# Windowed attention, bidirectional state-space mixer and gated feed-forward layers with adaptive modulation

A Trainium2 kernel in Tile, and a series of changes to it. Each change is traced through the code, then its result is given.

The kernel runs a two-layer block on 512 latent rows and 256 context rows, held as six tiles of 128 partitions. Layer 0 normalises and modulates the rows, forms keys, values and queries with `mm3`, which multiplies high and low float32r parts in three matmuls, and applies attention with a per-head sink term. Layer 1 runs a state-space mixer in eight groups, and each layer ends in a gated feed-forward part. Tiles come from pools opened and closed in a stack, so a later pool can use the room of a closed one. The scheduler derives its data waits from reads and writes of tiles, and a tile's release depends on all of its accessors.

## The inputs

The reference program's inputs, by name, type and shape:

~~~text
x: float32 [1, 512, 1024]
c: float32 [1, 1024]
ctx: float32 [1, 256, 1024]
c_ctx: float32 [1024]
ada_w: float32 [2, 1024, 6144]
ada_b: float32 [2, 6144]
norm_mix_g: float32 [2, 1024]
norm_ffn_g: float32 [2, 1024]
attn_w_qkv: float32 [1, 1024, 1536]
attn_w_o: float32 [1, 1024, 1024]
attn_sinks: float32 [1, 16]
ssm_w_in: float32 [1, 1024, 6208]
ssm_conv_w: float32 [1, 3, 4096]
ssm_conv_b: float32 [1, 4096]
ssm_dt_bias: float32 [1, 2, 32]
ssm_A_log: float32 [1, 2, 32]
ssm_D: float32 [1, 32]
ssm_norm_g: float32 [1, 2048]
ssm_w_out: float32 [1, 2048, 1024]
ffn_w_gate: float32 [2, 1024, 2816]
ffn_w_up: float32 [2, 1024, 2816]
ffn_w_down: float32 [2, 2816, 1024]
final_norm_g: float32 [1024]
~~~

## The kernel

This version passes the check below. Parts that the changes do not touch are left out, as marked.

~~~python
from contextlib import ExitStack
import numpy as np
import concourse.bass as bass
import concourse.tile as tile
from concourse import mybir
from concourse._compat import with_exitstack
F32 = mybir.dt.float32
F32R = mybir.dt.float32r
AF = mybir.ActivationFunctionType
ALU = mybir.AluOpType
AX = mybir.AxisListType
PSUM = bass.MemoryType.PSUM
P = 128
D = 1024
KT = D // P
L = 512
NL = L // P
C = 256
NC_ = C // P
NT = NL + NC_
NEG = -1e30
EPS = 1e-6
DFF = 2816
MFF = DFF // P
DIN = 2048
G = 8
# ... lines 27 to 45 left out
class Weights:
    def __init__(self, nc, raw):
        self.nc, self.raw, self.pools = nc, raw, []
        self.n = self.at = 0
    def slot(self):
        pool, tag = self.pools[self.at // 2 % len(self.pools)], ("whi", "wlo")[self.at % 2]
        self.at += 1
        return pool.tile([P, 1024], F32R, tag=tag, name=f"w{self.at}")
    def load(self, ap):
        t = self.raw.tile([P, 1024], F32, tag="raw", name=f"raw{self.n}")
# ... lines 56 to 60 left out
    def split(self, ap, gain=None, eng=None):
# ... lines 62 to 69 left out
        else:
            m = n // ap.shape[1]
            for i in range(ap.shape[1]):
                sl = slice(i * m, (i + 1) * m)
                g = gain[:, i:i + 1]
                nc.scalar.activation(out=hi[:, sl], in_=t[:, sl], func=AF.Copy, scale=g)
                nc.vector.scalar_tensor_tensor(out=lo[:, sl], in0=t[:, sl], scalar=g, in1=hi[:, sl].bitcast(F32),
                                               op0=ALU.mult, op1=ALU.subtract)
# ... lines 78 to 84 left out
        def put(i, j, src):
            hi, lo = f[i, j]
            nc.scalar.copy(out=hi, in_=src)
            nc.vector.tensor_tensor(out=lo, in0=src, in1=hi.bitcast(F32), op=ALU.subtract)
# ... lines 89 to 105 left out
def kernel_body(ctx: ExitStack, tc: tile.TileContext, x, c, ctx_in, c_ctx, ada_w, ada_b,
                      norm_mix_g, norm_ffn_g, w_qkv, w_o, sinks, w_in, conv_w, conv_b, dt_bias,
                      A_log, ssm_D, ssm_norm_g, w_out, ffn_gate, ffn_up, ffn_down, final_g,
                      base_c, att_c, ssm_c, out):
    nc = tc.nc
    xs = [x[0, t * P:(t + 1) * P, :] for t in range(NL)] + [ctx_in[0, t * P:(t + 1) * P, :] for t in range(NC_)]
    cp = ctx.enter_context(tc.tile_pool(name="cp", bufs=1))
    raw = ctx.enter_context(tc.tile_pool(name="raw", bufs=4))
    w1 = ctx.enter_context(tc.tile_pool(name="w1", bufs=4, reuse_waits="tile"))
    small = ctx.enter_context(tc.tile_pool(name="small", bufs=4))
    dram = ctx.enter_context(tc.tile_pool(name="dram", bufs=1, space=bass.MemoryType.DRAM))
    es_ada = ExitStack()
    adat = es_ada.enter_context(tc.tile_pool(name="adat", bufs=1))
    es_w = ExitStack()
    w2 = es_w.enter_context(tc.tile_pool(name="w2", bufs=4, reuse_waits="tile"))
    W = Weights(nc, raw)
    W.pools = [w1, w2]
    def mm3(ps, ah, al, bh, bl, start, stop):
        nc.tensor.matmul(ps, lhsT=ah, rhs=bh, start=start, stop=False)
        nc.tensor.matmul(ps, lhsT=ah, rhs=bl, start=False, stop=False)
        nc.tensor.matmul(ps, lhsT=al, rhs=bh, start=False, stop=stop)
    es_o = ExitStack()
    hp = es_o.enter_context(tc.tile_pool(name="hA", bufs=NT, reuse_waits="tile"))
    es_a = ExitStack()
    atp = es_a.enter_context(tc.tile_pool(name="att", bufs=1, reuse_waits="tile"))
    a2 = es_a.enter_context(tc.tile_pool(name="att2", bufs=2, reuse_waits="tile"))
    es_e = ExitStack()
    early = es_e.enter_context(tc.tile_pool(name="early", bufs=2, reuse_waits="tile"))
    xn = {t: early.tile([P, D], F32, name=f"xn0_{t}", bufs=1) for t in (4, 5, 0, 1, 2, 3)}
    ident = cp.tile([P, P], F32, name="ident")
    nc.scalar.dma_start(out=ident, in_=base_c)
    negsink = cp.tile([P, 16], F32, name="negsink")
    sinkb = atp.tile([P, 16], F32, name="sinkb")
    cs = cp.tile([P, KT, 32], F32, name="cs")
    vecA = cp.tile([P, 48], F32, name="vecA")
    vecB = cp.tile([P, P], F32, name="vecB")
    vecC = cp.tile([P, P], F32, name="vecC")
    half = cp.tile([P, 1], F32, name="half")
    a_neg = cp.tile([P, 64], F32, name="a_neg")
    warm = cp.tile([P, 1], F32, name="warm")
    nc.vector.memset(half, -0.5)
    nc.scalar.activation(out=warm, in_=half, func=AF.Silu)
    nc.gpsimd.memset(cs, 0.0)
    es_k = ExitStack()
    pt = es_k.enter_context(tc.tile_pool(name="ptK", bufs=1, space=PSUM, reuse_waits="tile"))
    pk = es_k.enter_context(tc.tile_pool(name="pkA", bufs=6, space=PSUM, reuse_waits="tile"))
    with tc.tile_pool(name="init", bufs=1) as ip:
        rowsA = ip.tile([48, P], F32, name="rowsA")
        rows_c = ip.tile([16, P], F32, name="rows_c")
        rowsB = ip.tile([P, P], F32, name="rowsB")
        rowsC = ip.tile([P, P], F32, name="rowsC")
# ... lines 157 to 159 left out
        for t in (4, 5):
            nc.scalar.dma_start(out=xn[t], in_=xs[t])
        tc_ = pk.tile([P, 512], F32, tag="kv", name="tpC")
        nc.tensor.transpose(tc_[:, 0:16], rows_c, ident[0:16, 0:16])
        nc.scalar.activation(out=cs[:, :, 0:2], in_=tc_[:, 0:16].rearrange("p (v k) -> p k v", v=2), func=AF.Silu)
        nc.scalar.dma_start(out=rowsA[0:16], in_=norm_mix_g.rearrange("l (k p) -> (l k) p", p=P))
        nc.scalar.dma_start(out=rowsA[16:32], in_=norm_ffn_g.rearrange("l (k p) -> (l k) p", p=P))
# ... lines 167 to 170 left out
        for t in range(NL):
            nc.scalar.dma_start(out=xn[t], in_=xs[t])
        nc.scalar.dma_start(out=sinkb, in_=sinks[0].partition_broadcast(P))
        tp = pk.tile([P, 512], F32, tag="kv", name="tpA")
        nc.tensor.transpose(tp[:, 0:48], rowsA, ident[0:48, 0:48])
        nc.vector.tensor_copy(out=vecA, in_=tp[:, 0:48])
        tq = pk.tile([P, 512], F32, tag="kv", name="tpB")
# ... lines 178 to 181 left out
    gmix = [vecA[:, 8 * i:8 * i + 8] for i in range(2)]
# ... lines 183 to 186 left out
    gates = {(i, j): dram.tile([2, D], F32, name=f"gate_{i}_{j}") for i in range(2) for j in (2, 5)}
    mod = {(i, j): cp.tile([P, 2, 8], F32, name=f"mod_{i}_{j}") for i in range(2) for j in range(6)}
    mod_gain = {(i, 1): gmix[i] for i in range(2)} | {(i, 4): gffn[i] for i in range(2)}
    def ada_steps(layer, ja, jb, ch, pp, slots=None):
        nm = f"{layer}_{ja}_{ch}"
        slots = slots or [(raw, "raw")]
        ps = pp.tile([P, 512], F32, tag="ada", name=f"ada_{nm}")
        src = ada_w[layer].rearrange("(u k p) (j n) -> u p k j n", p=P, k=2, j=6)[:, :, :, :, ch * 256:(ch + 1) * 256]
        units = []
        for u in range(KT // 2):
            pool, tag = slots[u % len(slots)]
            r = pool.tile([P, 1024], F32, tag=tag, name=f"ar_{nm}_{u}")
            rv = r.rearrange("p (k j n) -> p k j n", k=2, j=2)
            for i, j in enumerate((ja, jb)):
                nc.sync.dma_start(out=rv[:, :, i, :], in_=src[u, :, :, j, :])
            units.append(r)
        for i, k in enumerate((6, 7, 4, 5, 2, 3, 0, 1)):
# ... lines 204 to 208 left out
        sb = adat.tile([P, 512], F32, tag="adasb", name=f"adasb_{nm}")
# ... lines 210 to 214 left out
        part = small.tile([P, 4, 2], F32, tag="adap", name=f"adap_{nm}")
        nc.vector.tensor_reduce(out=part, in_=tp.rearrange("p (q g s) -> p q s g", q=4, g=4)[:, :, 0:2, :], axis=AX.X, op=ALU.add)
        for i, j in enumerate((ja, jb)):
            m = mod[layer, j][:, :, 2 * ch:2 * ch + 2].rearrange("p v k -> p k v")
            bias = vecB[:, 48 * layer + 8 * j + 2 * ch:48 * layer + 8 * j + 2 * ch + 2]
            nc.vector.tensor_tensor(out=m, in0=part[:, 2 * i:2 * i + 2], in1=bias.unsqueeze(2).broadcast_to([P, 2, 2]), op=ALU.add)
            gain = mod_gain.get((layer, j))
            if gain is not None:
# ... lines 223 to 232 left out
    def ada_chunk(*a):
        for _ in ada_steps(*a):
            pass
    def rms(xt, junk, n, name):
        ss = small.tile([P, 1], F32, tag="ss", name=f"ss_{name}")
        nc.scalar.activation(out=junk, in_=xt, func=AF.Square, accum_out=ss)
        nc.gpsimd.tensor_scalar(out=ss, in0=ss, scalar1=1.0 / n, scalar2=EPS, op0=ALU.mult, op1=ALU.add)
        r = small.tile([P, 1], F32, tag="rstd", name=f"rstd_{name}")
        nc.gpsimd.tensor_tensor(out=r, in0=ss, in1=half, op=ALU.pow)
        return r
    def affine(out_, in_, s, b, act):
        if act:
            nc.scalar.activation(out=out_, in_=in_, func=AF.Identity, scale=s, bias=b)
        else:
            nc.vector.tensor_scalar(out=out_, in0=in_, scalar1=s, scalar2=b, op0=ALU.mult, op1=ALU.add)
    def norm_steps(xt, v, layer, j, dst, name):
        xn = pools["nrm"].tile([P, D], F32, tag="xn", name=f"xn_{name}")
        r = rms(xt, xn, D, name)
        nc.vector.tensor_scalar(out=xn, in0=xt, scalar1=r, scalar2=None, op0=ALU.mult)
        yield
        for hf in range(2):
            ps = psum["c"].tile([P, 512], F32, name=f"ntr_{name}_{hf}")
            full = pools["nrm"].tile([P, 512], F32, tag="nfull", name=f"nfull_{name}_{hf}")
            for q in range(4):
                k = 4 * hf + q
                nc.tensor.transpose(ps[:, q * P:(q + 1) * P], xn[:, k * P:(k + 1) * P], ident)
            for q in range(4):
                k = 4 * hf + q
# ... lines 261 to 269 left out
    def norm_later(*a):
        g_ = norm_steps(*a)
        next(g_)
        lag.append(g_)
    def turn_oldest(keep=0):
        if len(lag) > keep:
            for _ in lag.pop(0):
                pass
    def on_pe():
        es = ExitStack()
        es.enter_context(tc.manual_schedule(engines={mybir.EngineType.PE}))
        return es
    class PP:
        def __init__(self, pool, tag, **kw):
            self.pool, self.tag, self.kw = pool, tag, kw
        def tile(self, shape, dt, tag=None, name=None, bufs=None):
            return self.pool.tile(shape, dt, tag=self.tag, name=name, **self.kw)
    tr_ps = PP(pt, "t")
    def col_unit(w, kk, c0):
        return W.split(w[kk * 256:(kk + 1) * 256, c0:c0 + 512].rearrange("(k p) n -> p k n", p=P))
    def col_units(w, c0):
        return [col_unit(w, kk, c0) for kk in range(4)]
    identr = atp.tile([P, P], F32R, name="identr")
    nc.vector.tensor_copy(out=identr, in_=ident)
    acst = atp.tile([P, 768 + 512], F32, name="acst")
    mask = acst[:, 0:768].rearrange("p (a n) -> p a n", a=2)
    rope_c = acst[:, 768:1024].rearrange("p (t f) -> p t f", t=NL)
    rope_s = acst[:, 1024:1280].rearrange("p (t f) -> p t f", t=NL)
    pairs = [(4, 5), (0, 1), (2, 3)]
    hh, hl, kvp = {}, {}, {}
    def norm_x(t):
        sq = early.tile([P, D], F32, tag="sq", name=f"sq0_{t}", bufs=1)
        r = rms(xn[t], sq, D, f"l0_{t}")
        nc.vector.tensor_scalar(out=xn[t], in0=xn[t], scalar1=r, scalar2=None, op0=ALU.mult)
        hh[t] = hp.tile([P, KT, P], F32R, tag="hi", name=f"h0hi_{t}")
        hl[t] = hp.tile([P, KT, P], F32R, tag="lo", name=f"h0lo_{t}")
        kvp[t] = pk.tile([P, 512], F32, tag="kv", name=f"kvp_{t}")
    kv = []
    first = [(raw, "raw"), (raw, "raw"), (w1, "whi"), (w2, "wlo")]
    def h_chunk(ch):
        for ta, tb_ in pairs:
            v = 0 if ta < NL else 1
            ps = pt.tile([P, 512], F32, tag="t", name=f"ntr0_{ch}_{ta}")
            pv = ps.rearrange("p (a k n) -> p k a n", a=2, k=2)
            full = early.tile([P, 2, 2, P], F32, tag="nfull", name=f"nfull0_{ch}_{ta}")
            for i, t in enumerate((ta, tb_)):
                for kk in range(2):
                    k = 2 * ch + kk
                    nc.tensor.transpose(pv[:, kk, i, :], xn[t][:, k * P:(k + 1) * P], ident)
            for kk in range(2):
                k = 2 * ch + kk
                affine(full[:, :, kk, :], pv[:, kk], mod[0, 1][:, v, k:k + 1], mod[0, 0][:, v, k:k + 1], kk == 1)
            for i, t in enumerate((ta, tb_)):
                sl = slice(2 * ch, 2 * ch + 2)
                nc.scalar.copy(out=hh[t][:, sl, :], in_=full[:, i])
                nc.vector.tensor_tensor(out=hl[t][:, sl, :], in0=full[:, i], in1=hh[t][:, sl, :].bitcast(F32), op=ALU.subtract)
    def kv_chunk(ch):
        for p_ in pairs:
            for t in p_:
                for kk in range(2):
                    k = 2 * ch + kk
                    wh, wl = kv[ch]
                    sl = slice(kk * 512, kk * 512 + 512)
                    mm3(kvp[t], hh[t][:, k, :], hl[t][:, k, :], wh[:, sl], wl[:, sl], k == 0, k == KT - 1)
    ada_ps = PP(pt, "ada")
    ada_chunk(0, 0, 1, 0, ada_ps, first)
    norm_x(4)
    norm_x(5)
    kv.append(col_unit(w_qkv[0], 0, 1024))
    for t in range(NL):
        norm_x(t)
    ada_chunk(0, 0, 1, 1, ada_ps, first)
    h_chunk(0)
    for ch in range(4):
# ... lines 344 to 349 left out
        else:
            with tc.issue_after(W.last.ins):
                nc.sync.dma_start(out=acst, in_=att_c)
        kv_chunk(ch)
    def rope(ps, t, nh, name):
        n = nh * 64
        t1 = a2.tile([P, 512], F32, tag="rope1", name=f"rp1_{name}", bufs=1)
        t2 = a2.tile([P, 512], F32, tag="rope2", name=f"rp2_{name}", bufs=1)
        nc.vector.tensor_tensor(out=t1[:, :n].rearrange("p (h f) -> p h f", h=nh), in0=ps[:, :n].rearrange("p (h f) -> p h f", h=nh),
                                in1=rope_c[:, t:t + 1, :].broadcast_to([P, nh, 64]), op=ALU.mult)
        v4 = lambda ap: ap.rearrange("p (h a s f) -> p h a s f", h=nh, a=2, s=2)
        sv = rope_s[:, t, :].rearrange("p (a s f) -> p a s f", a=2, s=2)
        for s in range(2):
            nc.vector.tensor_tensor(out=v4(t2[:, :n])[:, :, :, s, :], in0=v4(ps[:, :n])[:, :, :, 1 - s, :],
                                    in1=sv[:, :, s, :].unsqueeze(1).broadcast_to([P, nh, 2, 16]), op=ALU.mult)
        nc.gpsimd.tensor_tensor(out=t1[:, :n], in0=t1[:, :n], in1=t2[:, :n], op=ALU.add)
        return t1[:, :n]
    es_e.close()
    late = es_a.enter_context(tc.tile_pool(name="late", bufs=2, reuse_waits="tile"))
    kth = atp.tile([P, 4, L + C], F32R, name="kth")
    ktl = atp.tile([P, 4, L + C], F32R, name="ktl")
    vt = [None] * NT
    kk_of = {}
    def kv_evac(t):
        ps = kvp[t]
        vt[t] = atp.tile([P, 4, 64], F32, name=f"v_{t}")
        nc.scalar.copy(out=vt[t], in_=ps[:, 256:512].rearrange("p (g d) -> p g d", g=4))
        kf = rope(ps, t, 4, f"k{t}") if t < NL else ps[:, 0:256]
        kf = kf.rearrange("p (g d) -> p g d", g=4).unsqueeze(2).broadcast_to([P, 4, 2, 64])
        kk = kk_of[t] = late.tile([P, 2, 4, 2, 64], F32R, tag="pr", name=f"kk_{t}", bufs=6)
        nc.scalar.copy(out=kk[:, 0], in_=kf)
        nc.vector.tensor_tensor(out=kk[:, 1], in0=kf, in1=kk[:, 0].bitcast(F32), op=ALU.subtract)
    def k_turn(t, pools):
        k0 = (t - NL) * P if t >= NL else C + t * P
        for i, dst in enumerate((kth, ktl)):
            tp = pools[i].tile([P, 512], F32R, tag="t", name=f"ktp_{t}_{i}")
# ... lines 386 to 389 left out
    def q_gemm(w, k, pool):
        t, b = work[w]
        if k == 0:
            qps[w] = pool.tile([P, 512], F32, tag="g", name=f"q_{t}_{b}")
        wh, wl = qw[b][k // 2]
        sl = slice((k % 2) * 512, (k % 2) * 512 + 512)
        mm3(qps[w], hh[t][:, k, :], hl[t][:, k, :], wh[:, sl], wl[:, sl], k == 0, k == KT - 1)
    def q_evac(w):
        t, b = work[w]
# ... lines 399 to 401 left out
        q = qhl[w] = a2.tile([P, 8, 2, 64], F32R, tag="qhl", name=f"qhl_{t}_{b}", bufs=1)
        nc.scalar.copy(out=q[:, :, 0, :], in_=qf)
        nc.vector.tensor_tensor(out=q[:, :, 1, :], in0=qf, in1=q[:, :, 0, :].bitcast(F32), op=ALU.subtract)
    def q_turn(w, i):
        t, b = work[w]
        if i == 0:
            qT[t, b] = late.tile([P, 8, P], F32R, tag="qT", name=f"qT_{t}_{b}")
        tp = pt.tile([P, 512], F32R, tag="t", name=f"qtp_{t}_{b}_{i}")
# ... lines 410 to 431 left out
    pt = es_a.enter_context(tc.tile_pool(name="ptA", bufs=3, space=PSUM, reuse_waits="tile"))
    tr_ps = PP(pt, "t")
    pg = es_a.enter_context(tc.tile_pool(name="pgA", bufs=3, space=PSUM, reuse_waits="tile"))
    psS = es_a.enter_context(tc.tile_pool(name="psS", bufs=1, space=PSUM, reuse_waits="tile"))
    oh, ol = [None] * NT, [None] * NT
    soft = {}
    def keys_of(t):
        return [NL, NL + 1] + (list(range(max(0, t - 1), min(NL - 1, t + 1) + 1)) if t < NL else [])
    def scores(t, b, h0, nh):
        q = qT[t, b]
        g = 2 * b + h0 // 4
        nm = f"{t}_{b}_{h0}"
        k_lo, k_hi = max(0, t - 1), min(NL - 1, t + 1)
        n = len(keys_of(t)) * P
        hd = slice(8 * b + h0, 8 * b + h0 + nh)
        pr = late.tile([P, 1284], F32, tag="pr", name=f"pr_{nm}", bufs=6).rearrange("p (r n) -> p r n", r=nh)
        nc.gpsimd.tensor_scalar(out=pr[:, :, n], in0=negsink[:, hd], scalar1=-8.0, scalar2=None, op0=ALU.mult)
        mx = small.tile([P, 4], F32, tag="mx", name=f"mx_{nm}")[:, :nh]
        if t >= NL:
            S = psS.tile([P, 1024], F32, tag="S", name=f"S_{nm}")
            for r in range(nh):
                for i, kk in enumerate((kth, ktl)):
                    nc.tensor.matmul(S[:, r * C:(r + 1) * C], lhsT=q[:, h0 + r, :], rhs=kk[:, g, 0:C], start=i == 0, stop=i == 1)
            sv = S.rearrange("p (r n) -> p r n", r=nh)
            nc.vector.tensor_reduce(out=mx, in_=sv, axis=AX.X, op=ALU.max)
            nc.scalar.copy(out=pr[:, :, :n], in_=sv)
            yield
        for r in range(nh if t < NL else 0):
            S = psS.tile([P, 1024], F32, tag="S", name=f"S_{nm}_{r}")
            pv = pr[:, r, :n]
            for i, kk in enumerate((kth, ktl)):
                nc.tensor.matmul(S[:, 256:512], lhsT=q[:, h0 + r, :], rhs=kk[:, g, 0:C], start=i == 0, stop=i == 1)
                nc.tensor.matmul(S[:, 512:512 + n - C], lhsT=q[:, h0 + r, :],
                                 rhs=kk[:, g, C + k_lo * P:C + (k_hi + 1) * P], start=i == 0, stop=i == 1)
            sv = S[:, 256:256 + n]
            mk = acst[:, 0:n]
            if t == 0:
                mk = mask[:, :, 0:256]
                sv, pv = sv.rearrange("p (a n) -> p a n", a=2), pv.rearrange("p (a n) -> p a n", a=2)
            nc.vector.tensor_tensor_reduce(out=pv, in0=sv, in1=mk, scale=1.0, scalar=-3e38,
                                           op0=ALU.add, op1=ALU.max, accum_out=mx[:, r:r + 1])
            if r == 0:
                yield
        neg = small.tile([P, 4], F32, tag="neg", name=f"neg_{nm}")[:, :nh]
        nc.vector.scalar_tensor_tensor(out=neg, in0=mx, scalar=-0.125, in1=negsink[:, hd], op0=ALU.mult, op1=ALU.min)
        soft[t, b, h0] = (pr, neg)
        yield
    def weights(t, b, h0, nh):
        pr, neg = soft[t, b, h0]
        nm = f"{t}_{b}_{h0}"
        n = len(keys_of(t)) * P
        den = small.tile([P, 4], F32, tag="den", name=f"den_{nm}")[:, :nh]
        rin = small.tile([P, 4], F32, tag="rin", name=f"rin_{nm}")[:, :nh]
        for r in range(nh):
            pv = pr[:, r, :n + 1]
            e_ = nc.scalar.activation(out=pv, in_=pv, func=AF.Exp, bias=neg[:, r:r + 1], scale=0.125, accum_out=den[:, r:r + 1])
        if (t, b, h0) == seq[0][:3]:
            with tc.issue_after(e_.ins):
                nc.scalar.dma_start(out=a_neg, in_=A_log[0].rearrange("d h -> (d h)").partition_broadcast(P))
                nc.scalar.activation(out=a_neg, in_=a_neg, func=AF.Exp)
                nc.vector.tensor_scalar(out=a_neg, in0=a_neg, scalar1=-1.0, scalar2=None, op0=ALU.mult)
        nc.vector.reciprocal(out=rin, in_=den)
        for r in range(nh):
            pv = pr[:, r, :n]
            nc.vector.tensor_scalar(out=pv, in0=pv, scalar1=rin[:, r:r + 1], scalar2=None, op0=ALU.mult)
    po = {}
    def evac(dst, src):
        nc.scalar.copy(out=dst, in_=src)
    def values(t, b, h0, nh):
        pr, _ = soft.pop((t, b, h0))
        keys = keys_of(t)
        g = 2 * b + h0 // 4
        nm = f"{t}_{b}_{h0}"
        w = nh * P
        turned = []
        def turn(k0):
            kts = keys[k0:k0 + 4 // nh]
            m = w * len(kts)
            tp = pt.tile([P, 512], F32, tag="t", name=f"ptp_{nm}_{k0}")
# ... lines 511 to 513 left out
            ph = late.tile([P, 512], F32, tag="ph", name=f"ph_{nm}_{k0}", bufs=3)
            evac(ph[:, :m], tp[:, :m])
            turned.append(ph)
        def use(k0):
            if b == 0 and h0 == 0 and k0 == 0:
                oh[t] = hp.tile([P, KT, P], F32R, tag="hi", name=f"ohi_{t}")
                ol[t] = hp.tile([P, KT, P], F32R, tag="lo", name=f"olo_{t}")
            if h0 % 4 == 0 and k0 == 0:
                po[t, g] = pg.tile([P, 512], F32, tag="g", name=f"po_{t}_{g}")
            dst = po[t, g][:, 64 * (h0 % 4):64 * (h0 % 4) + 64 * nh].rearrange("p (a q) -> p a q", q=P)
            ph = turned[k0 * nh // 4]
            for a, kt in enumerate(keys[k0:k0 + 4 // nh]):
                pv = ph[:, w * a:w * a + w].rearrange("p (a e q) -> p e a q", e=2, q=P)
                for e in range(2):
                    nc.tensor.matmul(dst[64 * e:64 * e + 64], lhsT=vt[kt][:, g, :], rhs=pv[:, e], start=k0 + a == 0,
                                     stop=k0 + a == len(keys) - 1)
            if k0 + 4 // nh >= len(keys) and (h0 + nh) % 4 == 0:
                pov = po.pop((t, g))[:, 0:2 * P].rearrange("p (a q) -> p a q", a=2)
                nc.scalar.copy(out=oh[t][:, 2 * g:2 * g + 2, :], in_=pov)
# ... lines 533 to 535 left out
        return [lambda k0=k0: turn(k0) for k0 in ks], [lambda k0=k0: use(k0) for k0 in ks]
    seq, first_of = [], []
    for w, (t, b) in enumerate(work):
        nh = 2 if t < NL else 4
        first_of.append(len(seq))
        seq += [(t, b, h0, nh) for h0 in range(0, 8, nh)]
    fill = []
    def ada_pieces(*a):
        g_ = ada_steps(*a, tr_ps)
        return [(99, -9, lambda: next(g_, None), None)] * (5 if a[1] == 2 and a[3] == 3 else 3)
# ... lines 546 to 555 left out
    while adas:
        fill += [(len(seq) - 2,) + f_[1:] for f_ in ada_pieces(*adas.pop(0))]
    owed = [0.0]
    def filler(i, share):
# ... lines 560 to 571 left out
    def fill_now(n):
        for _ in range(n):
            fill.pop(0)[2]()
    nc.vector.tensor_scalar(out=negsink, in0=sinkb, scalar1=-1.0, scalar2=None, op0=ALU.mult)
    for _ in scores(*seq[0]):
        pass
    fill_now(1)
# ... lines 579 to 581 left out
    fill_now(1)
    for _ in scores(*seq[1]):
        pass
    k_turn(0, (pt, pt))
    fill_now(1)
    weights(*seq[0])
    k_turn(1, (pt, pt))
    fill_now(1)
    rest = []
    for i, u in enumerate(seq):
        sc_ = scores(*seq[i + 2]) if i + 2 < len(seq) else iter(())
        if i + 1 < len(seq):
            weights(*seq[i + 1])
        turn, use = values(*u)
        if i in (1, 2):
# ... lines 597 to 615 left out
    for f_ in fill:
        f_[2]()
    es_a.close()
    gp = ctx.enter_context(tc.tile_pool(name="gate", bufs=1, side="right", reuse_waits="tile"))
    es_q = ExitStack()
    hq = es_q.enter_context(tc.tile_pool(name="hQ", bufs=1, side="right", reuse_waits="tile"))
    es_n = ExitStack()
    pools["nrm"] = es_n.enter_context(tc.tile_pool(name="nrm0", bufs=2, side="right", reuse_waits="tile"))
    es_b = ExitStack()
    tb = es_b.enter_context(tc.tile_pool(name="tB", bufs=2, reuse_waits="tile"))
    pm = ctx.enter_context(tc.tile_pool(name="pm", bufs=2, space=PSUM, reuse_waits="tile"))
    psum = {k: PP(pm, k) for k in "abcd"}
    x_mid = dram.tile([NT, P, D], F32, name="x_mid")
    def h_tiles(name, ctx_too=True):
        hr, hc = pools["hr"], pools["hc"]
        r = [hr.tile([P, KT, L], F32R, tag="lat_hi", name=f"{name}_lh"), hr.tile([P, KT, L], F32R, tag="lat_lo", name=f"{name}_ll")]
        if ctx_too:
            r += [hc.tile([P, KT, C], F32R, tag="ctx_hi", name=f"{name}_ch"), hc.tile([P, KT, C], F32R, tag="ctx_lo", name=f"{name}_cl")]
# ... lines 634 to 639 left out
    def load_gate(layer, j, n):
        r = []
        for v in range(n):
            t = gp.tile([P, D], F32, tag=f"g{v}", name=f"gate_{layer}_{j}_{v}")
# ... lines 644 to 646 left out
    def add_gated(xt, ps, gate, hf, tmp, name):
        sl = slice(hf * 512, hf * 512 + 512)
        g = tmp.tile([P, 512], F32, tag="gt", name=f"gt_{name}", bufs=2)
# ... lines 650 to 652 left out
        def __init__(self, halves, parts):
            self.halves, self.n = halves, P * len(halves[0])
            self.q = {(k, n): parts[2 * n + k] for n in range(2) for k in range(2)}
        def col(self, t):
            return sum(self.halves, []).index(t) * P
        def dst(self, t):
            n = t in self.halves[1]
            c = self.halves[n].index(t) * P
            return [[self.q[k, n][i][:, :, c:c + P] for k in range(2)] for i in range(2)]
        def put(self, j, ks, src):
            hi, lo = [x_[:, ks] for x_ in self.f[j]]
            nc.scalar.copy(out=hi, in_=src)
            nc.vector.tensor_tensor(out=lo, in0=src, in1=hi.bitcast(F32), op=ALU.subtract)
# ... lines 666 to 682 left out
        def factor_5(self):
            for i in range(2):
                self.put(5, slice(2 * i, 2 * i + 2), self.t1[i])
    h2 = Blocks([[0, 1, 4], [2, 3, 5]], [[hq.tile([P, 4, 384], F32R, name=f"h2_{i}{e}") for e in "hl"] for i in range(4)])
# ... lines 687 to 690 left out
    for t, hf in [(t, hf) for t in (4, 0, 1, 5) for hf in range(2)] + [(t, hf) for hf in range(2) for t in (2, 3)]:
        v = 0 if t < NL else 1
        if hf == 0:
            x1[t] = tb.tile([P, D], F32, tag="x1", name=f"x1_{t}")
            nc.scalar.dma_start(out=x1[t], in_=xs[t])
        ps = psum["ab"[hf]].tile([P, 512], F32, name=f"wo_{t}_{hf}")
# ... lines 697 to 710 left out
    w2 = es_w.enter_context(tc.tile_pool(name="w2f", bufs=2, reuse_waits="tile"))
# ... lines 712 to 714 left out
    def ffn(layer, h, extra, acc, xt, gate, es, sections, order, between, up_done, finish, mid):
# ... lines 716 to 719 left out
        ap_ = es.enter_context(tc.tile_pool(name=f"act{layer}", bufs=bufs, reuse_waits="tile"))
        tf = es.enter_context(tc.tile_pool(name=f"tF{layer}", bufs=2, reuse_waits="tile"))
        src = lambda w, m: w[layer][:, m * P:(m + 1) * P].rearrange("(k p) n -> p k n", p=P)
        def pair(dt, name):
            return [[ap_.tile([P, n], dt, tag=tag, name=f"{tag}_{layer}_{name}_{i}") for tag in ("ah", "al")] for i in range(2)]
# ... lines 725 to 730 left out
        def up_first():
            a = pair(F32, "f0")
            us = [[[x_.rearrange("p (k n) -> p k n", k=KT) for x_ in W.split(src(w, m))] for w in (ffn_gate, ffn_up)] for m in range(2)]
            for e in range(8):
                y_, x_, i = e // 4, e // 2 % 2, e % 2
                ps = psum["ad"[e % 2]].tile([P, 512], F32, name=f"p_{layer}_{y_}_{x_}_{i}")[:, 0:nh]
# ... lines 737 to 752 left out
        def up_strassen(m):
# ... lines 754 to 756 left out
            for e, (i, j) in enumerate(seq):
                (c11, c12), (c21, c22) = [[a[x_][i][:, s_] for s_ in q] for x_ in range(2)]
                ps = psum["ac"[e % 2]].tile([P, 512], F32, name=f"p_{layer}_{m}_{i}_{j}")[:, 0:nh]
# ... lines 760 to 774 left out
        for si, size in enumerate(sections):
# ... lines 776 to 788 left out
            def down(t, hf, i0, i1):
                if i0 == 0:
                    pd[t, hf] = psum["bd"[hf]].tile([P, 512], F32, name=f"pd_{layer}_{si}_{t}_{hf}")
# ... lines 792 to 810 left out
    xp = es_x.enter_context(tc.tile_pool(name="xres", bufs=1, reuse_waits="tile"))
    xt = []
    for t in range(NT):
        xt.append(xp.tile([P, D], F32, name=f"y_{t}"))
    G2 = []
    chunks = [(1, 0, 1, ch) for ch in range(4)] + [(1, 2, 5, ch) for ch in range(4)] + [(1, 3, 4, ch) for ch in range(4)]
    DT = "bd"
    def ada_between(m):
        if m == 4:
            G2.extend(load_gate(0, 5, 2))
        if m == 18:
            for e, t in enumerate((4, 5, 0, 1, 2, 3)):
                r = raw.tile([P, D], F32, tag="raw", name=f"xr_{t}")
# ... lines 824 to 834 left out
    def more():
        es_n.close()
        ht = es_t.enter_context(tc.tile_pool(name="hT", bufs=1, side="right", reuse_waits="tile"))
        tmp = [xt[t][:, 0:768] for t in (5, 4, 3, 2, 1)]
        return ([[ht.tile([P, 4, 384], F32R, name=f"h2_{i}{e}") for e in "hl"] for i in range(4, 7)],
                [t_.rearrange("p (k n) -> p k n", k=2) for t_ in tmp])
    def up_done():
        es_t.close()
        es_q.close()
        pools["hr"] = ctx.enter_context(tc.tile_pool(name="hR", bufs=1, side="right", reuse_waits="tile"))
        pools["gt"] = ctx.enter_context(tc.tile_pool(name="gt", bufs=2, side="right", reuse_waits="tile"))
        pools["hc"] = es_h.enter_context(tc.tile_pool(name="hC", bufs=1, side="right", reuse_waits="tile"))
        pools["nrm"] = es_n1.enter_context(tc.tile_pool(name="nrm", bufs=2, side="right", reuse_waits="tile"))
# ... lines 848 to 866 left out
    LA = dict(zip((4, 5, 0, 1, 2, 3), "ns,s,ns,s,,".split(",")))
# ... lines 868 to 875 left out
    RB, YB = 4, 4
    ENGINES = [mybir.EngineType.PE, mybir.EngineType.DVE, mybir.EngineType.Activation, mybir.EngineType.Pool, mybir.EngineType.SP]
    sc = es_s.enter_context(tc.tile_pool(name="sc", bufs=1, reuse_waits="tile"))
    y_mid = dram.tile([NL, P, DIN], F32, name="y_mid")
    scst = sc.tile([P, 5 * P], F32, name="scst")
    nc.scalar.dma_start(out=scst, in_=ssm_c)
    tri = [scst[:, i * P:(i + 1) * P] for i in range(5)]
    dskip = sc.tile([P, 32], F32, name="dskip")
    nc.scalar.dma_start(out=dskip, in_=ssm_D[0].partition_broadcast(P))
    dtb = sc.tile([64, 1], F32, name="dtb")
    nc.scalar.dma_start(out=dtb, in_=dt_bias[0].rearrange("d h -> (d h)").unsqueeze(1))
    dt = sc.tile([P, NT, 64], F32, name="dt")
    cum = sc.tile([P, NL, 64], F32, name="cum")
    ecum = sc.tile([P, NL, 64], F32, name="ecum")
    dtw = sc.tile([P, NT, 64], F32, name="dtw")
    dec = sc.tile([P, NL, 64], F32, name="dec")
    cum_rows = dram.tile([2, 32, L], F32, name="cum_rows")
    sp = es_s.enter_context(tc.tile_pool(name="sp", bufs=2, reuse_waits="tile"))
    def dt_steps():
        r_ = W.load(w_in[0][:, 6144:6208].rearrange("(k p) n -> p k n", p=P))[:, 0:512]
        yield
        wh, wl = [sp.tile([P, 512], F32R, tag="w", name=f"dt_w{i}") for i in range(2)]
        nc.scalar.copy(out=wh, in_=r_)
        nc.vector.tensor_tensor(out=wl, in0=r_, in1=wh.bitcast(F32), op=ALU.subtract)
        ta = sp.tile([P, 2048], F32, tag="H", name="dt_a", bufs=1)
        tb_ = sp.tile([P, 1024], F32, tag="y", name="dt_b", bufs=1)
# ... lines 902 to 905 left out
        for n, hs, off in ((C, hD[2:4], L), (L, hD[0:2], 0)):
            yield
            ps = psum["a"].tile([P, 512], F32, name=f"dt_{n}")
# ... lines 909 to 912 left out
        tp = psum["d"].tile([P, 512], F32, name="dtT")
# ... lines 914 to 936 left out
        pc = psum["c"].tile([P, 512], F32, name="cum_ps")
# ... lines 938 to 942 left out
        ptot = psum["c"].tile([P, 512], F32, name="tot_ps")
# ... lines 944 to 946 left out
        ct = psum["d"].tile([P, 512], F32, name="cumT")
# ... lines 948 to 955 left out
        pe = psum["c"].tile([P, 512], F32, name="end_ps")
# ... lines 957 to 969 left out
        def __init__(self, ap, k):
            self.ap, self.k = ap, k
        def load(self):
            self.raw = W.load(self.ap)
        def hi(self):
            W.at += W.at % 2
            self.h, self.l = W.slot(), W.slot()
            nc.scalar.copy(out=self.h, in_=self.raw)
        def lo(self):
            nc.vector.tensor_tensor(out=self.l, in0=self.raw, in1=self.h.bitcast(F32), op=ALU.subtract)
            self.h, self.l = [x_.rearrange("p (k n) -> p k n", k=self.k) for x_ in (self.h, self.l)]
    banks = {"ac": "ab", "bd": "d"}
    turn_of = {"ac": 0, "bd": 0}
    def bank(kind, name):
        turn_of[kind] += 1
        tags = banks[kind]
        return psum[tags[turn_of[kind] % len(tags)]].tile([P, 512], F32, name=name)
    def group(g):
        r, st, steps = {}, {}, {}
        def new(name, shape, **kw):
            r[name] = sp.tile(shape, F32, tag=name, name=f"{name}_{g}", **kw)
        def step(name):
            def add(f):
                steps[name] = f
                return f
            return add
        def get(name, shape, **kw):
            if name not in r:
                new(name, shape, **kw)
            return r[name]
        def xt():
            return get("xt", [P, NL, 256])
        def xc():
            return get("xc", [P, NC_, 256])
# ... lines 1004 to 1035 left out
            def _():
                nc.scalar.activation(out=st["f" + n], in_=st["f" + n], func=AF.Silu)
# ... lines 1038 to 1045 left out
            def _():
                nc.scalar.copy(out=rows(), in_=st["t" + n][:, 0:w].rearrange("p (t f) -> p t f", f=P))
        for i in range(2):
            cols = slice(i * P, (i + 1) * P)
            product(f"x{i}", f"x{i}", False, 2 * g + i, lambda i=i: sp.tile([P, L], F32, tag="xf", name=f"xf_{g}_{i}"),
                    lambda cols=cols: xt()[:, :, cols])
            product(f"k{i}", f"x{i}", True, 2 * g + i, lambda i=i: sp.tile([P, C], F32, tag="xcf", name=f"xcf_{g}_{i}", bufs=3),
                    lambda cols=cols: xc()[:, :, cols])
        product("b", "b", False, 16 + g, lambda: get("B", [P, L]), lambda: get("bt", [P, NL, P]))
        product("bc", "b", True, 16 + g, lambda: sp.tile([P, C], F32, tag="xcf", name=f"bcf_{g}", bufs=3), lambda: get("bc", [P, NC_, P]))
# ... lines 1056 to 1063 left out
        def z_silu(t):
            nc.scalar.activation(out=get("z", [P, NL, 256])[:, t, :], in_=st["z", t][:, 0:256], func=AF.Silu)
        for t in range(NL):
            steps |= {f"g_z{t}_0": lambda t=t: z_piece(t, 0), f"g_z{t}_1": lambda t=t: z_piece(t, 1), f"z_{t}": lambda t=t: z_silu(t)}
        def bc64(ap):
            return ap.unsqueeze(2).broadcast_to([P, 4, 64])
        def heads_of(ap):
            return ap.rearrange("p (h f) -> p h f", h=4)
# ... lines 1072 to 1077 left out
        def masked(d):
            r[f"cb{d}"] = sp.tile([P, NL, P], F32, tag=f"cb{d}", name=f"cb_{g}_{d}", bufs=1)
            nc.vector.tensor_tensor(out=r[f"cb{d}"], in0=st["cb"].rearrange("p (t i) -> p t i", t=NL),
                                    in1=tri[d].unsqueeze(1).broadcast_to([P, NL, P]), op=ALU.mult)
        def head(h):
# ... lines 1083 to 1085 left out
            def _():
                st["R", h] = sp.tile([P, 2, NL, P], F32, tag="R", name=f"R_{g}_{h}", bufs=RB)
                nc.sync.dma_start(out=st["R", h].rearrange("p d t i -> p d (t i)"), in_=cum_rows[:, col, :].partition_broadcast(P))
            @step(f"SU_{h}")
            def _():
                e = st["R", h][:, 0]
                nc.vector.tensor_tensor(out=e, in0=e, in1=cum[:, :, col:col + 1].broadcast_to([P, NL, P]), op=ALU.subtract)
            @step(f"ST_{h}")
            def _():
                R = st["R", h]
# ... lines 1096 to 1099 left out
            def _():
                e = st["R", h][:, 0]
                nc.scalar.activation(out=e, in_=e, func=AF.Exp)
            @step(f"WM_{h}")
            def _():
                st["w", h] = sp.tile([P, NL, P], F32, tag="w", name=f"w_{g}_{h}")
                nc.gpsimd.tensor_tensor(out=st["w", h], in0=r["cb0"], in1=dt[:, 0:NL, col:col + 1].broadcast_to([P, NL, P]), op=ALU.mult)
# ... lines 1107 to 1113 left out
            def _():
                nc.vector.tensor_tensor(out=st["w", h], in0=st["R", h][:, 0], in1=st["w", h], op=ALU.mult)
# ... lines 1116 to 1125 left out
        def weighted(src, t, dirs, key):
            if key not in st:
                st[key] = sp.tile([P, 2, 256], F32, tag="xw", name=f"xw_{g}_{key}")
# ... lines 1129 to 1131 left out
        def ctx_product(u):
            if u == 0:
                st["hc"] = bank("bd", f"hc_{g}")
            nc.tensor.matmul(st["hc"], lhsT=r["bc"][:, u, :], rhs=st["xc", u].rearrange("p d f -> p (d f)"), start=u == 0, stop=u == NC_ - 1)
        def ctx_state(d):
            H = get("H", [P, NL, 2, 256], bufs=1)
            nc.scalar.copy(out=H[:, (NL - 1) * d, d, :], in_=st["hc"][:, 256 * d:256 * d + 256])
        def weigh_outer():
            weighted(r["xt"][:, 0, :], 0, (0,), ("v", "03"))
            weighted(r["xt"][:, 3, :], 3, (1,), ("v", "03"))
# ... lines 1142 to 1146 left out
        def inner(t):
            ps = st["s", t] = bank("bd", f"st_{g}_{t}")
            nc.tensor.matmul(ps, lhsT=r["bt"][:, t, :], rhs=st["v", t].rearrange("p d f -> p (d f)"), start=True, stop=True)
        def decayed(t, d):
            nc.gpsimd.tensor_tensor(out=heads_of(r["H"][:, t + 1 - 2 * d, d, :]), in0=heads_of(r["H"][:, t, d, :]),
                                    in1=bc64(dec[:, t, 32 * d + 4 * g:32 * d + 4 * g + 4]), op=ALU.mult)
        def advanced(t, d):
            dst = r["H"][:, t + 1 - 2 * d, d, :]
            nc.vector.tensor_tensor(out=dst, in0=st["s", t][:, 256 * d:256 * d + 256], in1=dst, op=ALU.add)
        def output(t):
            @step(f"po_{t}")
            def _():
                po = st["po", t] = bank("bd", f"po_{g}_{t}")
                nc.tensor.matmul(po, lhsT=r["C"][:, t * P:(t + 1) * P], rhs=r["H"][:, t].rearrange("p d f -> p (d f)"), start=True, stop=True)
            @step(f"YO_{t}")
            def _():
                yo = st["yo", t] = sp.tile([P, 2, 4, 64], F32, tag="yo", name=f"yo_{g}_{t}")
# ... lines 1164 to 1166 left out
            def _():
                yo = st["yo", t]
                nc.gpsimd.tensor_tensor(out=yo[:, 0], in0=yo[:, 0], in1=yo[:, 1], op=ALU.add)
            @step(f"yb_{t}")
            def _():
                yt = r["y"][:, t]
                nc.gpsimd.tensor_tensor(out=yt, in0=yt, in1=st["yo", t][:, 0], op=ALU.add)
            @step(f"YF_{t}")
            def _():
                yf = st["yf", t] = sp.tile([P, 256], F32, tag="yf", name=f"yf_{g}_{t}", bufs=YB)
                nc.vector.tensor_tensor(out=yf, in0=r["y"][:, t].rearrange("p h f -> p (h f)"), in1=r["z"][:, t, :], op=ALU.mult)
            @step(f"sq_{t}")
            def _():
                ss = st["ss", t] = small.tile([P, 1], F32, tag="ss", name=f"ss_y_{g}_{t}")
                nc.scalar.activation(out=r["y"][:, t].rearrange("p h f -> p (h f)"), in_=st["yf", t], func=AF.Square, accum_out=ss)
            @step(f"ss_{t}")
            def _():
                ss = st["ss", t]
                nc.gpsimd.tensor_scalar(out=ss, in0=ss, scalar1=1.0 / 256, scalar2=EPS, op0=ALU.mult, op1=ALU.add)
                rr = st["rr", t] = small.tile([P, 1], F32, tag="rstd", name=f"rstd_y_{g}_{t}")
                nc.gpsimd.tensor_tensor(out=rr, in0=ss, in1=half, op=ALU.pow)
            @step(f"nr_{t}")
            def _():
                nc.scalar.mul(out=st["yf", t], in_=st["yf", t], mul=st["rr", t])
            @step(f"out_{t}")
            def _():
                nc.sync.dma_start(out=y_mid[t][:, g * 256:(g + 1) * 256], in_=st["yf", t])
# ... lines 1194 to 1205 left out
    PERIOD = 55.0
    PLACES = [{n: float(v) for n, v in zip(s_.split()[0::2], s_.split()[1::2])} for s_ in ("""
# ... lines 1208 to 1233 left out
    def y_transposed(half, t, dst, pool, banks):
        for q in range(2):
            yr = pool.tile([P, 512], F32, name=f"yr_{half}_{t}_{q}")
            c0 = half * D + q * 512
            nc.scalar.dma_start(out=yr, in_=y_mid[t][:, c0:c0 + 512])
            tp = psum[banks].tile([P, 512], F32, name=f"yT_{half}_{t}_{q}")
# ... lines 1240 to 1245 left out
    def wout_units(half, hf):
        return [W.split(w_out[0][kk * 256:(kk + 1) * 256, hf * 512:(hf + 1) * 512].rearrange("(k p) n -> p k n", p=P),
                        gain=gssm[:, 2 * kk:2 * kk + 2]) for kk in range(4 * half, 4 * half + 4)]
    def wout_gemm(half, hf, t, units, src, bank, tmp):
        ps = psum[bank].tile([P, 512], F32, name=f"so_{half}_{t}_{hf}")
# ... lines 1251 to 1256 left out
    def xs_later():
        for n in ("ctx_hi", "ctx_lo"):
            x2 = pools["hc"].tile([P, 2, D], F32, tag=n, name=f"xs_{n}")
# ... lines 1260 to 1263 left out
        def __init__(self, hf, kk):
            super().__init__(w_out[0][kk * 256:(kk + 1) * 256, hf * 512:(hf + 1) * 512].rearrange("(k p) n -> p k n", p=P), 2)
            self.gain = gssm[:, 2 * kk:2 * kk + 2]
# ... lines 1267 to 1272 left out
        def lo(self):
            for i in range(2):
                nc.vector.scalar_tensor_tensor(out=self.l[:, i], in0=self.raw[:, i], scalar=self.gain[:, i:i + 1],
                                               in1=self.h[:, i].bitcast(F32), op0=ALU.mult, op1=ALU.subtract)
    def y_load(t):
        if t % 2:
            yr[t] = [sp.tile([P, 512], F32, tag="xf", name=f"yr_{t}_{q}") for q in range(2)]
        else:
            v_ = sp.tile([P, NL, 256], F32, tag="xt" if t == 0 else "z", name=f"yr_{t}").rearrange("p n f -> p (n f)")
# ... lines 1282 to 1330 left out
    def at(x_, f, *a):
        todo.append((x_, lambda: f(*a)))
    def unit_at(n, load, hi, lo):
        for s_, x_ in zip("LHD", (load, hi, lo)):
            at(x_, do, f"{s_}_{n}", 0)
# ... lines 1336 to 1364 left out
    def delay(n, g):
        return (12.0, 7.0, 3.0, 0.0)[min(max(g - (n[:2] == "R_"), 0), 3)]
# ... lines 1367 to 1388 left out
    w2 = es_w.enter_context(tc.tile_pool(name="w2b", bufs=4, reuse_waits="tile"))
    W.pools = [w1, w2]
    hx = es_w.enter_context(tc.tile_pool(name="hX", bufs=1, reuse_waits="tile"))
    es_y = ExitStack()
    yp = es_y.enter_context(tc.tile_pool(name="yT", bufs=1, reuse_waits="tile"))
    ty = es_y.enter_context(tc.tile_pool(name="tY", bufs=2, reuse_waits="tile"))
    yB = [yp.tile([P, KT, L], F32R, name=f"yB_{n}") for n in range(2)]
# ... lines 1396 to 1410 left out
    xp = es_f.enter_context(tc.tile_pool(name="fgp", bufs=1, reuse_waits="tile"))
    fg = xp.tile([P, D], F32, name="fg")
    nc.scalar.dma_start(out=fg, in_=final_g.partition_broadcast(P))
    outs = {}
    def finish(t, hf, ps, tf):
        sl = slice(hf * 512, hf * 512 + 512)
        if hf == 0:
            outs[t] = tf.tile([P, D], F32, tag="xn", name=f"out_{t}", bufs=2), small.tile([P, 2], F32, tag="fs", name=f"fs_{t}")
# ... lines 1419 to 1427 left out
        rr = small.tile([P, 1], F32, tag="rstd", name=f"rstd_fin_{t}")
# ... lines 1429 to 1437 left out
    def after_ssm(e):
        if e == 1:
            turn_oldest()
    def more1():
        es_n1.close()
        yp1 = es_f.enter_context(tc.tile_pool(name="y1", bufs=1, side="right", reuse_waits="tile"))
        ys.extend(yp1.tile([P, D], F32, name=f"ys_{t}") for t in range(NL))
        tmp = [ys[t][:, c0:c0 + 512].rearrange("p (k n) -> p k n", k=2) for t, c0 in ((3, 0), (3, 512), (2, 0), (2, 512), (1, 0))]
        return [[hx.tile([P, 4, L // 2], F32R, name=f"hF_{i}{e}") for e in "hl"] for i in range(4, 7)], tmp
# ... lines 1447 to 1456 left out
_INS = ['x', 'c', 'ctx', 'c_ctx', 'ada_w', 'ada_b', 'norm_mix_g', 'norm_ffn_g', 'attn_w_qkv', 'attn_w_o', 'attn_sinks',
        'ssm_w_in', 'ssm_conv_w', 'ssm_conv_b', 'ssm_dt_bias', 'ssm_A_log', 'ssm_D', 'ssm_norm_g', 'ssm_w_out',
        'ffn_w_gate', 'ffn_w_up', 'ffn_w_down', 'final_norm_g']
def kernel(**inputs):
# ... lines 1461 to 1466 left out
    for name, a in named:
        arrays[f"in_{name}_dram"] = a
        args.append(nc.dram_tensor(f"in_{name}_dram", a.shape, mybir.dt.from_np(a.dtype), kind="ExternalInput").ap())
    args.append(nc.dram_tensor("out_0_dram", (1, L, D), F32, kind="ExternalOutput").ap())
# ... lines 1471 to 1475 left out
~~~

## The check

Each version is built for the chip and then run in the instruction-level simulator with its race detector on. The run must end, and the outputs must be finite and agree with the reference within bounds. A version can fail by a data race (a PSUM bank conflict among them), a semaphore race, a deadlock, NaN or inf, wrong values, a read of memory that it has not written, or a refusal by the build. The simulator fills memory that was never written with NaN and refuses most reads of bytes that still belong to an earlier tile. Tile gives a tile its slot at its first write; tiles of one tag take their slots in the order in which the code first writes them, while other ready work may be reordered; a deadlock over slots is found when the kernel is built.

## Change 1, to the kernel above

~~~diff
--- before.py
+++ after.py
@@ -124,18 +124,9 @@
         nc.tensor.matmul(ps, lhsT=ah, rhs=bh, start=start, stop=False)
         nc.tensor.matmul(ps, lhsT=ah, rhs=bl, start=False, stop=False)
         nc.tensor.matmul(ps, lhsT=al, rhs=bh, start=False, stop=stop)
-    es_o = ExitStack()
-    hp = es_o.enter_context(tc.tile_pool(name="hA", bufs=NT, reuse_waits="tile"))
-    es_a = ExitStack()
-    atp = es_a.enter_context(tc.tile_pool(name="att", bufs=1, reuse_waits="tile"))
-    a2 = es_a.enter_context(tc.tile_pool(name="att2", bufs=2, reuse_waits="tile"))
-    es_e = ExitStack()
-    early = es_e.enter_context(tc.tile_pool(name="early", bufs=2, reuse_waits="tile"))
-    xn = {t: early.tile([P, D], F32, name=f"xn0_{t}", bufs=1) for t in (4, 5, 0, 1, 2, 3)}
     ident = cp.tile([P, P], F32, name="ident")
     nc.scalar.dma_start(out=ident, in_=base_c)
     negsink = cp.tile([P, 16], F32, name="negsink")
-    sinkb = atp.tile([P, 16], F32, name="sinkb")
     cs = cp.tile([P, KT, 32], F32, name="cs")
     vecA = cp.tile([P, 48], F32, name="vecA")
     vecB = cp.tile([P, P], F32, name="vecB")
@@ -150,6 +141,7 @@
     pt = es_k.enter_context(tc.tile_pool(name="ptK", bufs=1, space=PSUM, reuse_waits="tile"))
     pk = es_k.enter_context(tc.tile_pool(name="pkA", bufs=6, space=PSUM, reuse_waits="tile"))
     with tc.tile_pool(name="init", bufs=1) as ip:
+        sinkb = ip.tile([P, 16], F32, name="sinkb")
         rowsA = ip.tile([48, P], F32, name="rowsA")
         rows_c = ip.tile([16, P], F32, name="rows_c")
         rowsB = ip.tile([P, P], F32, name="rowsB")
@@ -157,8 +149,6 @@
         nc.gpsimd.memset(rowsC, 0.0)
         nc.scalar.dma_start(out=rows_c[0:8], in_=c.rearrange("b (k p) -> (b k) p", p=P))
         nc.scalar.dma_start(out=rows_c[8:16], in_=c_ctx.rearrange("(k p) -> k p", p=P))
-        for t in (4, 5):
-            nc.scalar.dma_start(out=xn[t], in_=xs[t])
         tc_ = pk.tile([P, 512], F32, tag="kv", name="tpC")
         nc.tensor.transpose(tc_[:, 0:16], rows_c, ident[0:16, 0:16])
         nc.scalar.activation(out=cs[:, :, 0:2], in_=tc_[:, 0:16].rearrange("p (v k) -> p k v", v=2), func=AF.Silu)
@@ -168,8 +158,6 @@
         nc.scalar.dma_start(out=rowsB[0:96], in_=ada_b.rearrange("l (k p) -> (l k) p", p=P))
         nc.scalar.dma_start(out=rowsB[96:128], in_=conv_b.rearrange("l (k p) -> (l k) p", p=P))
         nc.scalar.dma_start(out=rowsC[0:96], in_=conv_w.rearrange("l w (k p) -> (l w k) p", p=P))
-        for t in range(NL):
-            nc.scalar.dma_start(out=xn[t], in_=xs[t])
         nc.scalar.dma_start(out=sinkb, in_=sinks[0].partition_broadcast(P))
         tp = pk.tile([P, 512], F32, tag="kv", name="tpA")
         nc.tensor.transpose(tp[:, 0:48], rowsA, ident[0:48, 0:48])
@@ -179,6 +167,7 @@
         nc.tensor.transpose(tq[:, 128:256], rowsC, ident)
         nc.vector.tensor_copy(out=vecB, in_=tq[:, 0:128])
         nc.vector.tensor_copy(out=vecC, in_=tq[:, 128:256])
+        nc.vector.tensor_scalar(out=negsink, in0=sinkb, scalar1=-1.0, scalar2=None, op0=ALU.mult)
     gmix = [vecA[:, 8 * i:8 * i + 8] for i in range(2)]
     gffn = [vecA[:, 16 + 8 * i:24 + 8 * i] for i in range(2)]
     gssm = vecA[:, 32:48]
@@ -279,6 +268,13 @@
         es = ExitStack()
         es.enter_context(tc.manual_schedule(engines={mybir.EngineType.PE}))
         return es
+    es_o = ExitStack()
+    hp = es_o.enter_context(tc.tile_pool(name="hA", bufs=NT, reuse_waits="tile"))
+    es_a = ExitStack()
+    atp = es_a.enter_context(tc.tile_pool(name="att", bufs=1, reuse_waits="tile"))
+    a2 = es_a.enter_context(tc.tile_pool(name="att2", bufs=2, reuse_waits="tile"))
+    es_e = ExitStack()
+    early = es_e.enter_context(tc.tile_pool(name="early", bufs=2, reuse_waits="tile"))
     class PP:
         def __init__(self, pool, tag, **kw):
             self.pool, self.tag, self.kw = pool, tag, kw
@@ -296,8 +292,10 @@
     rope_c = acst[:, 768:1024].rearrange("p (t f) -> p t f", t=NL)
     rope_s = acst[:, 1024:1280].rearrange("p (t f) -> p t f", t=NL)
     pairs = [(4, 5), (0, 1), (2, 3)]
-    hh, hl, kvp = {}, {}, {}
-    def norm_x(t):
+    xn, hh, hl, kvp = {}, {}, {}, {}
+    def load_x(t):
+        xn[t] = early.tile([P, D], F32, name=f"xn0_{t}", bufs=1)
+        nc.sync.dma_start(out=xn[t], in_=xs[t])
         sq = early.tile([P, D], F32, tag="sq", name=f"sq0_{t}", bufs=1)
         r = rms(xn[t], sq, D, f"l0_{t}")
         nc.vector.tensor_scalar(out=xn[t], in0=xn[t], scalar1=r, scalar2=None, op0=ALU.mult)
@@ -333,11 +331,11 @@
                     mm3(kvp[t], hh[t][:, k, :], hl[t][:, k, :], wh[:, sl], wl[:, sl], k == 0, k == KT - 1)
     ada_ps = PP(pt, "ada")
     ada_chunk(0, 0, 1, 0, ada_ps, first)
-    norm_x(4)
-    norm_x(5)
+    load_x(4)
+    load_x(5)
     kv.append(col_unit(w_qkv[0], 0, 1024))
     for t in range(NL):
-        norm_x(t)
+        load_x(t)
     ada_chunk(0, 0, 1, 1, ada_ps, first)
     h_chunk(0)
     for ch in range(4):
@@ -348,9 +346,11 @@
         if ch < 3:
             h_chunk(ch + 1)
         else:
-            with tc.issue_after(W.last.ins):
-                nc.sync.dma_start(out=acst, in_=att_c)
+            nc.sync.dma_start(out=acst, in_=att_c)
         kv_chunk(ch)
+    nc.scalar.dma_start(out=a_neg, in_=A_log[0].rearrange("d h -> (d h)").partition_broadcast(P))
+    nc.scalar.activation(out=a_neg, in_=a_neg, func=AF.Exp)
+    nc.vector.tensor_scalar(out=a_neg, in0=a_neg, scalar1=-1.0, scalar2=None, op0=ALU.mult)
     def rope(ps, t, nh, name):
         n = nh * 64
         t1 = a2.tile([P, 512], F32, tag="rope1", name=f"rp1_{name}", bufs=1)
~~~

The change opens the `hA`, `att`, `att2` and `early` pools after `init` closes, loads `xn` in `load_x` on the sync queue, moves `sinkb` into `init`, and adds earlier computations of `negsink` and `a_neg`. Two things are to be checked: whether each `xn[t]` has landed before `rms` reads it, and whether `sinkb` still owns its bytes at every read that feeds `negsink`.

`load_x` makes `xn[t]` with `name=f"xn0_{t}", bufs=1`, issues `nc.sync.dma_start(out=xn[t], in_=xs[t])` and then calls `rms`, whose Square activation reads all 1024 columns. The calls cover 4, 5 and 0 to 3, so six names have six slots. The load writes the whole tile, and the activation waits for it as a read after a write. The page "DMA: Bandwidth & Descriptors" of the Trainium skill states that the full 16 counts mean the data has landed, so each `xn[t]` is complete when read.

`sinkb` has two readers: the added line inside `init`, and the kept line before the first `scores`, which is written after `init` closes. The release of `sinkb` depends on both, so a tile of `hA` or `early` on those bytes waits for both. The kept line needs only the landed load and the earlier write of `negsink`; its output lies in `cp`. It uses nothing from the newer pools, so it is ready early and may be issued ahead of their work. The wait closes no circle, and both reads find the sinks.

Verdict: it passes the check.

Result: the version passed the check.

## Change 2, to the kernel above

~~~diff
--- before.py
+++ after.py
@@ -150,6 +150,7 @@
     pt = es_k.enter_context(tc.tile_pool(name="ptK", bufs=1, space=PSUM, reuse_waits="tile"))
     pk = es_k.enter_context(tc.tile_pool(name="pkA", bufs=6, space=PSUM, reuse_waits="tile"))
     with tc.tile_pool(name="init", bufs=1) as ip:
+        sinkb = ip.tile([P, 16], F32, name="sinkb")
         rowsA = ip.tile([48, P], F32, name="rowsA")
         rows_c = ip.tile([16, P], F32, name="rows_c")
         rowsB = ip.tile([P, P], F32, name="rowsB")
@@ -157,8 +158,6 @@
         nc.gpsimd.memset(rowsC, 0.0)
         nc.scalar.dma_start(out=rows_c[0:8], in_=c.rearrange("b (k p) -> (b k) p", p=P))
         nc.scalar.dma_start(out=rows_c[8:16], in_=c_ctx.rearrange("(k p) -> k p", p=P))
-        for t in (4, 5):
-            nc.scalar.dma_start(out=xn[t], in_=xs[t])
         tc_ = pk.tile([P, 512], F32, tag="kv", name="tpC")
         nc.tensor.transpose(tc_[:, 0:16], rows_c, ident[0:16, 0:16])
         nc.scalar.activation(out=cs[:, :, 0:2], in_=tc_[:, 0:16].rearrange("p (v k) -> p k v", v=2), func=AF.Silu)
~~~

The change allocates a second `sinkb` in the `init` pool, rebinding the name, and removes the scalar-queue loads of `xn[4]` and `xn[5]`. Two things are to be checked: whether `sinkb` still owns its bytes when the `negsink` computation before `scores` reads it, and whether `xn[4]` and `xn[5]` are written before `norm_x` reads them.

`sinkb` first names a tile of `atp` and then, inside `init`, `ip.tile([P, 16], F32, name="sinkb")`. The scalar-queue load and the `negsink` line both follow the rebinding, so both use the `init` tile. The `negsink` line is written after `init` closes, but the tile's release depends on that read too, and the read needs only the load. A later tile on those bytes waits, and the read is ready without it. This place holds.

`xn` is built over `(4, 5, 0, 1, 2, 3)`, and the deleted loop was `for t in (4, 5):`. The loop that stays is `for t in range(NL):`, with `NL` = 512 // 128 = 4, so it fills 0 to 3. After the first `ada_chunk` comes `norm_x(4)`. Its `rms` issues the Square activation on `xn[4]`, reading 1024 columns that no load has written. The VectorE multiply after `rms` does write `xn[4]`, but it needs `r`, which comes from that read. The simulator refuses the read at `xn[4]`, ahead of the same fault in `norm_x(5)`.

Verdict: it reads memory that it has not written, or goes out of bounds.

Result: the version read memory that it had not written, or went out of bounds.

~~~text
RuntimeError: Attempt to read data for sbuf tensor xn0_4_87 (id: 6) accessed memory that's uninitialized
~~~

## Change 3, on top of change 1

~~~diff
--- before.py
+++ after.py
@@ -484,12 +484,7 @@
         rin = small.tile([P, 4], F32, tag="rin", name=f"rin_{nm}")[:, :nh]
         for r in range(nh):
             pv = pr[:, r, :n + 1]
-            e_ = nc.scalar.activation(out=pv, in_=pv, func=AF.Exp, bias=neg[:, r:r + 1], scale=0.125, accum_out=den[:, r:r + 1])
-        if (t, b, h0) == seq[0][:3]:
-            with tc.issue_after(e_.ins):
-                nc.scalar.dma_start(out=a_neg, in_=A_log[0].rearrange("d h -> (d h)").partition_broadcast(P))
-                nc.scalar.activation(out=a_neg, in_=a_neg, func=AF.Exp)
-                nc.vector.tensor_scalar(out=a_neg, in0=a_neg, scalar1=-1.0, scalar2=None, op0=ALU.mult)
+            nc.scalar.activation(out=pv, in_=pv, func=AF.Exp, bias=neg[:, r:r + 1], scale=0.125, accum_out=den[:, r:r + 1])
         nc.vector.reciprocal(out=rin, in_=den)
         for r in range(nh):
             pv = pr[:, r, :n]
@@ -572,7 +567,6 @@
     def fill_now(n):
         for _ in range(n):
             fill.pop(0)[2]()
-    nc.vector.tensor_scalar(out=negsink, in0=sinkb, scalar1=-1.0, scalar2=None, op0=ALU.mult)
     for _ in scores(*seq[0]):
         pass
     fill_now(1)
~~~

The change removes the load and computation of `a_neg` from `weights` and the `negsink` computation before the first `scores`, leaving the earlier copy of each. Two things are to be checked: whether `a_neg` holds the negated exponential of `A_log` for its later readers, and whether the `negsink` write inside the `init` block reads a live `sinkb` and reaches every reader in `scores` and `weights`.

`a_neg` is a `[P, 64]` tile of `cp`, a pool entered on `ctx` with `bufs=1`. After the `kv_chunk` loop the version it starts from loads `A_log[0]` into the whole tile, applies `AF.Exp` in place and multiplies by -1.0. Each step reads what the one before wrote, so the scheduler orders load, ScalarE and VectorE in that sequence. The removed trio reloaded the same input and applied the same two steps, so the tile already holds the same values when `weights` is first called. `e_` served only the removed `issue_after`.

The `negsink` line inside `init` follows the `sinkb` load and waits for its completion; `init` is still open there, and the release of `sinkb` depends on this read. The output is a `cp` tile, which outlives `init`. In `scores` the Pool line with `in0=negsink[:, hd]` and the VectorE line with `in1=negsink[:, hd]` read it, both after that write by dependence. `weights` gets it through `soft[t, b, h0]`, as `pr` and `neg`. Every reader sees the negated sinks.

Verdict: it passes the check.

Result: the version passed the check.

## Change 4, to the kernel above

~~~diff
--- before.py
+++ after.py
@@ -348,9 +348,11 @@
         if ch < 3:
             h_chunk(ch + 1)
         else:
-            with tc.issue_after(W.last.ins):
-                nc.sync.dma_start(out=acst, in_=att_c)
+            nc.sync.dma_start(out=acst, in_=att_c)
         kv_chunk(ch)
+    nc.scalar.dma_start(out=a_neg, in_=A_log[0].rearrange("d h -> (d h)").partition_broadcast(P))
+    nc.scalar.activation(out=a_neg, in_=a_neg, func=AF.Exp)
+    nc.vector.tensor_scalar(out=a_neg, in0=a_neg, scalar1=-1.0, scalar2=None, op0=ALU.mult)
     def rope(ps, t, nh, name):
         n = nh * 64
         t1 = a2.tile([P, 512], F32, tag="rope1", name=f"rp1_{name}", bufs=1)
~~~

The change issues the `acst` load without `tc.issue_after(W.last.ins)` and adds a load, exponential and negation of `a_neg` after the `kv_chunk` loop, while the one in `weights` stays. Two things are to be checked: whether `acst` has landed before `rope` and `scores` read it, and whether the second load of `a_neg` in `weights` replaces the whole tile before its exponential and negation run again.

`acst` has 768 + 512 = 1280 columns and its own name in `atp`, whose `bufs=1` gives it one slot. One DMA on the sync queue writes the whole tile. `rope` reads columns 768 to 1279 through `rope_c` and `rope_s`; `scores` reads `acst[:, 0:n]`, with `n` at most 5 * 128 = 640, or `mask`. These are reads of a written tile, so each waits for the DMA's completion. `tc.issue_after(W.last.ins)` added only an ordering edge for issue, with no data behind it. Its absence lets the load start sooner and leaves these waits in place.

The added trio leaves `a_neg` at minus the exponential of `A_log`. In `weights`, at `seq[0][:3]`, `nc.scalar.dma_start(out=a_neg, ...)` writes all 128 by 64 elements again. That write is ordered after the added VectorE negation, since both write the tile. The second `AF.Exp` reads after the reload has landed, so it sees `A_log` and not the earlier result. The second negation then yields the same values as the first.

Verdict: it passes the check.

Result: the version passed the check.
